# A change to a kernel

A Trainium2 kernel in raw Bass. Each change is traced through the code before it is run; then its result is given, and at the end why.

## The inputs

From the reference program:

~~~python
D_MODEL = 1024
BATCH = 1
SEQ = 512
DEPTH = 1
CHUNK = 64
EPS = 1e-6
ADA_PARTS = 6
M_HEADS = 4
M_HEAD_DIM = 256
M_WIDTH = M_HEADS * M_HEAD_DIM
CONV_WIDTH = 4
F_BIAS_LO = 3.0
F_BIAS_HI = 6.0
D_HEADS = 4
D_QK_DIM = 128
D_V_DIM = 2 * D_QK_DIM
D_QK_WIDTH = D_HEADS * 2 * D_QK_DIM
D_V_WIDTH = D_HEADS * D_V_DIM
Q_BLOCK = 128
IN_WIDTH = 2 * M_WIDTH + M_WIDTH + M_WIDTH + 2 * M_HEADS + 2 * D_QK_WIDTH + D_V_WIDTH + 2 * D_MODEL
P_HEADS = 8
N_KEYS = 128
N_EXPERTS = N_KEYS * N_KEYS
P_TOPK = 16
P_QUERY_DIM = 256
P_HALF = P_QUERY_DIM // 2
P_TOKEN_BLOCK = 128
kernel_name = "hybrid_mlstm_diffattn_peer_block"
_drawn_inputs = setup_inputs
def setup_inputs(seed: int = 0) -> dict:
    key = jax.random.key(seed)
    ks = jax.random.split(key, 26)
    f32 = jnp.float32
    def nrm(k, shape, scale):
        return jax.random.normal(k, shape, f32) * scale
    def gain(k, width):
        return 1.0 + nrm(k, (DEPTH, width), 0.05)
    f_bias = jnp.linspace(F_BIAS_LO, F_BIAS_HI, M_HEADS, dtype=f32)
    b_if = jnp.concatenate([nrm(ks[9], (DEPTH, M_HEADS), 0.1),
                            f_bias + nrm(ks[10], (DEPTH, M_HEADS), 0.1)], axis=-1)
    return {
        "x": nrm(ks[0], (BATCH, SEQ, D_MODEL), 1.0),
        "c": nrm(ks[1], (BATCH, D_MODEL), 1.0),
        "w_ada": nrm(ks[2], (DEPTH, D_MODEL, ADA_PARTS * D_MODEL), 0.5 * D_MODEL ** -0.5),
        "b_ada": nrm(ks[3], (DEPTH, ADA_PARTS * D_MODEL), 0.01),
        "g_pre_mix": gain(ks[4], D_MODEL),
        "g_post_mix": gain(ks[5], D_MODEL),
        "g_pre_ffn": gain(ks[6], D_MODEL),
        "g_post_ffn": gain(ks[7], D_MODEL),
        "w_in": nrm(ks[8], (DEPTH, D_MODEL, IN_WIDTH), D_MODEL ** -0.5),
        "b_if": b_if,
        "conv_w": nrm(ks[11], (DEPTH, CONV_WIDTH, 2 * M_WIDTH), CONV_WIDTH ** -0.5),
        "conv_b": nrm(ks[12], (DEPTH, 2 * M_WIDTH), 0.01),
        "m_head_gain": gain(ks[13], M_WIDTH),
        "lam_q1": nrm(ks[14], (DEPTH, D_QK_DIM), 0.1),
        "lam_k1": nrm(ks[15], (DEPTH, D_QK_DIM), 0.1),
        "lam_q2": nrm(ks[16], (DEPTH, D_QK_DIM), 0.1),
        "lam_k2": nrm(ks[17], (DEPTH, D_QK_DIM), 0.1),
        "d_head_gain": gain(ks[18], D_V_WIDTH),
        "w_br_m": nrm(ks[19], (DEPTH, M_WIDTH, D_MODEL), M_WIDTH ** -0.5),
        "w_br_d": nrm(ks[20], (DEPTH, D_V_WIDTH, D_MODEL), D_V_WIDTH ** -0.5),
        "w_out": nrm(ks[21], (DEPTH, D_MODEL, D_MODEL), D_MODEL ** -0.5),
        "w_query": nrm(ks[22], (DEPTH, D_MODEL, P_HEADS * P_QUERY_DIM), D_MODEL ** -0.5),
        "sub_keys": nrm(ks[23], (DEPTH, P_HEADS, 2, N_KEYS, P_HALF), P_HALF ** -0.5),
        "expert_u": nrm(ks[24], (DEPTH, N_EXPERTS, D_MODEL), D_MODEL ** -0.5),
        "expert_v": nrm(ks[25], (DEPTH, N_EXPERTS, D_MODEL), (P_HEADS * P_TOPK) ** -0.5),
    }
def setup_inputs(seed=0):
    import zlib
    import numpy as np
    out = dict(_drawn_inputs(seed))
    spreads = {}
    factors = {'g_post_ffn': 4.135, 'conv_b': 7.845}
    for name, (base, spread) in spreads.items():
        noise = np.random.default_rng([zlib.crc32(name.encode()), seed]).standard_normal(out[name].shape)
        drawn = base * np.exp(spread * noise) if base else spread * noise
        out[name] = jnp.asarray(drawn.astype(out[name].dtype))
    for name, factor in factors.items():
        out[name] = (out[name] * factor).astype(out[name].dtype)
    return out
~~~

## The kernel

This version passes the check below. Parts that the changes do not touch are left out, as marked.

~~~python
import math
from contextlib import ExitStack
import numpy as np
import concourse.bass as bass
from concourse import mybir
F32 = mybir.dt.float32
F32R = mybir.dt.float32r
U32 = mybir.dt.uint32
ALU = mybir.AluOpType
ACT = mybir.ActivationFunctionType
AX_X = mybir.AxisListType.X
P = 128
# ... lines 13 to 31 left out
C_DV, C_GM, C_GD = C_DQ + 2 * D, C_DQ + 3 * D, C_DQ + 4 * D
R_BADA, R_GPREMIX, R_GPOSTMIX, R_GPREFFN, R_GPOSTFFN, R_CONVB, R_C, NROWS_A = 0, 48, 56, 64, 72, 80, 96, 104
R_CONVW, R_MGAIN, R_DGAIN, NROWS_B = 0, 64, 72, 80
def wait(eng, sem, value):
    if isinstance(value, int) and value <= 0:
        return
    eng.wait_ge(sem, value)
def pairs(eng, count, peel, peel_last=False):
# ... lines 40 to 44 left out
    elif end > first:
        with eng.Fori(first, end) as it:
# ... lines 47 to 49 left out
def settled(eng, value):
    return value if isinstance(value, int) else eng.snap(value)
HBUF = 4
BEGUN, BEGUN_K = 2, 7
# ... lines 54 to 79 left out
def ada_columns(eng_sum, w_cols, silu_c, acc, step_done, count0, late=None):
    for k in range(KD):
        if late is not None and k == KD // 2:
# ... lines 83 to 90 left out
def head_block(nc, con, slots, A, x_src, hi, lo):
# ... lines 92 to 94 left out
    with Alloc(nc, "head") as al:
# ... lines 96 to 100 left out
        raw = al.sb("raw", [P, groups, KD, GC])
# ... lines 102 to 120 left out
        summed, meaned, powed, normed, act_normed, turned, modded, hi_done, lo_done, w_hi, w_lo = map(
            al.sem, ("summed", "meaned", "powed", "normed", "act_normed", "turned", "modded", "hi_done", "lo_done",
                     "w_hi", "w_lo"))
        block = al.block()
        def rows(eng, dst, r, src, n, sem):
            eng.dma_start(dst[r:r + n, :], src.rearrange("(r p) -> r p", p=P)).then_inc(sem, 16)
        @block.sync
        def _(sp):
# ... lines 129 to 151 left out
            sp.wait_ge(w_lo, 1)
# ... lines 153 to 169 left out
        def _(pe):
# ... lines 171 to 202 left out
            def begin(c, ks):
                cs = slice(c * P, (c + 1) * P)
                for k in ks:
                    pe.wait_ge(lo_done, k + 1)
                    for n, (a, m) in enumerate(((slots.whi, hi), (slots.whi, lo), (slots.wlo, hi))):
# ... lines 208 to 232 left out
            pe.wait_ge(w_lo, 1)
# ... lines 234 to 240 left out
        def _(act):
# ... lines 242 to 251 left out
            def keep_row(i):
# ... lines 253 to 255 left out
                act.activation(row[i % 2][:], ps_row[0:1, 0:GC], ACT.Copy).then_inc(row_kept, 1)
# ... lines 257 to 265 left out
            for t in range(NT // 2, NT):
                act.activation(x[:, t], x[:, t], ACT.Copy, scale=rstd[:, t:t + 1]).then_inc(act_normed, 1)
            def split_hi(s):
                act.wait_ge(slots.landed[s], 16)
                act.activation(slots.whi[s][:], slots.raw[s][:], ACT.Copy).then_inc(w_hi, 1)
# ... lines 271 to 289 left out
        def _(dve):
# ... lines 291 to 302 left out
            def split_lo(s):
                dve.wait_ge(w_hi, s + 1)
                dve.tensor_tensor(slots.wlo[s][:], slots.raw[s][:], as_f32(slots.whi[s][:]),
                                  ALU.subtract).then_inc(w_lo, 1)
# ... lines 307 to 350 left out
class Slots:
    def __init__(self, al):
        self.whi = self.wlo = None
        self.raw = [al.sb(f"raw{i}", [P, KD, GC]) for i in range(2)]
        self.landed = [al.sem(f"landed{i}") for i in range(2)]
        self.loads = 0
    def rounded(self, al):
        self.whi, self.wlo = [[al.sb(f"{n}{i}", [P, KD, GC], F32R) for i in range(2)] for n in ("whi", "wlo")]
def project_block(nc, tag, slots, sections, make, ada=None, following=None, before=1, parts=False, begun=(), begun_k=0, closing=None,
                  between=None, third_here=False, third_next=False):
    with Alloc(nc, tag) as al:
        raw, landed, base = slots.raw, slots.landed, 16 * slots.loads
        whi, wlo = slots.whi, slots.wlo
        ahead = before + int(parts)
# ... lines 365 to 367 left out
        w_hi, w_lo, units = al.sem("w_hi"), al.sem("w_lo"), al.sem("units")
# ... lines 369 to 383 left out
        pieces = [slice(k, k + 2) for k in range(0, KD, 2)] if parts else []
        block = al.block()
        @block.sync
        def _(sp):
            if between:
                between[2](sp)
            for kind, groups, load, operand, gb, ub, per in plan:
                for it in range(groups // 2):
                    for s in range(2):
                        if gb + it > 0 and not (third_here and gb + 2 * it + s == 2):
                            src = load(sp, it, s)
                            wait(sp, w_lo, gb + 2 * it + s - 1 - before)
# ... lines 396 to 401 left out
            if following:
                sp.wait_ge(w_lo, g0 - 1 - before)
                sp.dma_start(raw[0][:], following(sp, 0, 0)).then_inc(landed[0], 16)
            if ada and g0 == to_group:
                n = to_group - from_group - 1
                sp.wait_ge(acc_step, KD * n)
                col = ada0 * P + n * GC
                sp.dma_start(ada_w[:], w_ada[col // GC].rearrange("p (k n) -> p k n", k=KD)).then_inc(ada_in, 16)
            if following:
                sp.wait_ge(w_lo, g0 - before)
                sp.dma_start(raw[1][:], following(sp, 0, 1)).then_inc(landed[1], 16)
            if third_next:
                sp.wait_ge(w_lo, g0 + 1 - before)
                sp.dma_start(raw[0][:], following(sp, 1, 0)).then_inc(landed[0], 16)
        @block.gpsimd
        def _(pool):
            if between:
                between[3](pool)
            for kind, groups, load, operand, gb, ub, per in plan:
                for it in pairs(pool, groups // 2, gb == 0):
                    for s in range(2):
                        if isinstance(it, int) and gb + 2 * it + s < ahead:
                            continue
                        pool.wait_ge(w_hi, gb + 2 * it + s + 1 - before)
                        pool.tensor_tensor(wlo[s][:], raw[s][:], as_f32(whi[s][:]), ALU.subtract).then_inc(w_lo, 1)
            if following:
                pool.wait_ge(w_hi, g0 + 1 - before)
                pool.tensor_tensor(wlo[0][:], raw[0][:], as_f32(whi[0][:]), ALU.subtract).then_inc(w_lo, 1)
        @block.tensor
        def _(pe):
            def ada_sums(n, s):
                pe.wait_ge(acc_step, KD * (n + 1))
                for m in range(2):
                    mm = pe.matmul(ps_ada[:, bass.ds(2 * n + m, 1)],
                                   acc[s][:, m * P:(m + 1) * P], con.ones[:, 0:1], start=True, stop=True)
                mm.then_inc(summed_up, 1)
            for sec, (kind, groups, load, operand, gb, ub, per) in enumerate(plan):
                if between and between[0] == sec:
                    between[1](pe)
                for it in pairs(pe, groups // 2, gb == 0):
                    for s in range(2):
                        group = gb + 2 * it + s if isinstance(it, int) else KD
                        if group >= ahead:
                            pe.wait_ge(w_lo, gb + 2 * it + s + 1 - before)
                        xh, xl = operand(s)
                        for c in range(per):
                            b = (s * per + c) % 4
                            use = (ub + s * per + c) // 4 + it * (2 * per // 4)
                            wait(pe, freed[b], use)
                            ks = range(KD)
                            if group == 0 and c < len(begun):
                                ks = range(begun_k, KD)
                            for k in ks:
                                if parts and group == before and c == 0 and k % 2 == 0:
                                    if k < KD - 2:
                                        pe.wait_ge(part_lo, k // 2 + 1)
                                    else:
                                        pe.wait_ge(w_lo, 1)
                                if kind != "N":
                                    cs = slice(c * P, (c + 1) * P)
                                    ops = ((whi[s][:, k, cs], xh[:, k, :]), (whi[s][:, k, cs], xl[:, k, :]),
                                           (wlo[s][:, k, cs], xh[:, k, :]))
                                    out = bank[b][:]
                                else:
                                    ts = slice(c * P, (c + 1) * P)
                                    ops = ((xh[:, k, ts], whi[s][:, k, :]), (xh[:, k, ts], wlo[s][:, k, :]),
                                           (xl[:, k, ts], whi[s][:, k, :]))
                                    out = bank[b][:, 0:GC]
                                for n, (a, m) in enumerate(ops):
                                    mm = pe.matmul(out, a, m, start=(k == 0 and n == 0), stop=(k == KD - 1 and n == 2))
                            mm.then_inc(units, 1)
                            if ada and begun and from_group == 0 and group == 1 and c == 0:
                                ada_sums(0, 0)
                        if ada and from_group <= gb < to_group and not (begun and from_group == 0 and group == 0):
                            ada_sums(gb - from_group + 2 * it + s, s)
            if closing:
                pe.wait_ge(w_lo, g0 + 1 - before)
                for b in range(2):
                    pe.wait_ge(freed[b], u0 // 4)
                closing(pe, bank[0:2])
        def view(eng):
            for sec, (kind, groups, load, operand, gb, ub, per) in enumerate(plan):
                for it in pairs(eng, groups // 2, True, sec == len(plan) - 1):
                    for s in range(2):
                        first = ub + (2 * it + s) * per
# ... lines 487 to 501 stand in the diff
                            wait(eng, summed_up, n - 1)
                            ada_columns(eng, ada_w, con.silu_c, acc[s][:], acc_step, KD * n)
                        for c in range(per):
                            b = (s * per + c) % 4
                            yield sec, it, s, c, first + c, bank[b], freed[b]
        @block.vector
        def _(dve):
            if parts:
                dve.wait_ge(landed[before], base + 16)
            for n, part in enumerate(pieces):
                hi_sem, lo_sem = (part_hi, part_lo) if n < len(pieces) - 1 else (w_hi, w_lo)
                hi, lo, src = whi[before][:, part], wlo[before][:, part], raw[before][:, part]
                dve.tensor_copy(hi, src).then_inc(hi_sem, 1)
                dve.wait_ge(hi_sem, n + 1 if hi_sem is part_hi else 1)
                dve.tensor_tensor(lo, src, as_f32(hi), ALU.subtract).then_inc(lo_sem, 1)
            empty_vector(dve, view(dve), units)
            if ada:
                n = 2 * (to_group - from_group)
                dve.wait_ge(summed_up, to_group - from_group)
                dve.tensor_tensor(con.ada[:, ada0:ada0 + n], ps_ada[:, 0:n], con.cols_a[:, ada0:ada0 + n],
                                  ALU.add).then_inc(ada_done, 1)
                if ada0 + n == 6 * KD:
                    dve.wait_ge(ada_done, 1)
                    dve.scalar_tensor_tensor(out=con.scale_b[:], in0=con.ada[:, 32:40], scalar=1.0,
                                             in1=con.cols_a[:, R_GPREFFN:R_GPREFFN + 8], op0=ALU.add, op1=ALU.mult)
                    for dst, gain, gate in ((con.gate_a, R_GPOSTMIX, 16), (con.gate_b, R_GPOSTFFN, 40)):
# ... lines 528 to 533 stand in the diff
    v = columns(w)
    def load(sp, it, s):
        return v[:, :, bass.ds(settled(sp, col0 + it * 2 * GC + s * step), GC)]
    return load
BRANCH_K, OUT_K, NEXT_K = 6, 6, 2
def begin_branch(pe, c, ks, bank, slots, y_hi, y_lo):
    cs = slice(c * P, (c + 1) * P)
    for k in ks:
        ops = ((slots.whi, y_hi), (slots.whi, y_lo), (slots.wlo, y_hi))
        for n, (a, m) in enumerate(ops):
            pe.matmul(bank[c][:], a[0][:, k, cs], m[:, k, :], start=(k == 0 and n == 0), stop=False)
class Aside:
    GROUPS, UNITS = 4, 8
    def __init__(self, al, slots, load, hT, dst, bank):
        self.slots, self.load, self.hT, self.dst, self.bank = slots, load, hT, dst, bank
        self.base = 16 * slots.loads
        slots.loads += self.GROUPS // 2
        self.whi, self.wlo = slots.whi, slots.wlo
        self.hi_done, self.lo_done, self.unit_done, self.unit_kept = map(
            al.sem, ("aside_hi_done", "aside_lo_done", "unit_done", "unit_kept"))
    def loads(self, sp, following):
        for g in range(2, self.GROUPS + 2):
            wait(sp, self.lo_done, 2 * (g - 2))
            src = self.load(sp, g // 2, g % 2) if g < self.GROUPS else following(sp, 0, g % 2)
            sp.dma_start(self.slots.raw[g % 2][:], src).then_inc(self.slots.landed[g % 2], 16)
    def split_hi(self, act, g, part):
        ks = slice(part * KD // 2, (part + 1) * KD // 2)
        if part == 0:
            act.wait_ge(self.slots.landed[g % 2], self.base + 16 * (g // 2 + 1))
            wait(act, self.unit_done, 2 * (g - 1))
        act.activation(self.whi[g % 2][:, ks], self.slots.raw[g % 2][:, ks], ACT.Copy).then_inc(self.hi_done, 1)
    def split_lo(self, dve, g, part):
        ks = slice(part * KD // 2, (part + 1) * KD // 2)
        dve.wait_ge(self.hi_done, 2 * (g - 1) + part + 1)
        dve.tensor_tensor(self.wlo[g % 2][:, ks], self.slots.raw[g % 2][:, ks], as_f32(self.whi[g % 2][:, ks]),
                          ALU.subtract).then_inc(self.lo_done, 1)
    def products(self, pe, u, quarter):
        g, s, cs = u // 2, u // 2 % 2, slice(u % 2 * P, (u % 2 + 1) * P)
        if g > 0:
            pe.wait_ge(self.lo_done, 2 * (g - 1) + quarter // 2 + 1)
        if quarter == 0:
            wait(pe, self.unit_kept, u)
        for k in range(quarter * KD // 4, (quarter + 1) * KD // 4):
            for i, (a, m) in enumerate(((self.whi, self.hT[0]), (self.whi, self.hT[1]), (self.wlo, self.hT[0]))):
                mm = pe.matmul(self.bank[:], a[s][:, k, cs], m[:, k, :], start=(k == 0 and i == 0),
                               stop=(k == KD - 1 and i == 2))
        if quarter == 3:
            mm.then_inc(self.unit_done, 1)
    def keep(self, act, u):
        act.wait_ge(self.unit_done, u + 1)
        act.activation(self.dst[:, u], self.bank[:], ACT.Copy).then_inc(self.unit_kept, 1)
def mlstm_inputs_block(nc, con, slots, A, hT, qk, v, out_gate, gates, begun):
    w = A["w_in"][0]
    ROWS_OF = ((0, 0), (32, HEADS))
    g = {}
    def load_gates(sp):
        sp.wait_ge(g["zeroed"], 1)
        for at, col in ROWS_OF:
            sp.dma_start(g["raw"][:, :, at:at + HEADS],
                         columns(w)[:, :, C_IF + col:C_IF + col + HEADS]).then_inc(g["landed"], 16)
    def zero_gates(pool):
        pool.memset(g["raw"][:], 0.0).then_inc(g["zeroed"], 1)
    def gate_products(pe):
        pe.wait_ge(g["cut"], 2)
        for k in range(KD):
            ops = ((g["hi"], hT[0]), (g["hi"], hT[1]), (g["lo"], hT[0]))
            for n, (a, m) in enumerate(ops):
                mm = pe.matmul(g["bank"][0:32 + HEADS, :], a[:, k, :], m[:, k, :], start=(k == 0 and n == 0),
                               stop=(k == KD - 1 and n == 2))
        mm.then_inc(g["done"], 1)
    def make(al):
        acc = [al.sb(f"acc{i}", [P, T]) for i in range(2)]
        conv, silu_done = al.sem("conv"), al.sem("silu_done")
        g["raw"] = al.sb("gate_raw", [P, KD, 32 + HEADS])
        g["hi"], g["lo"] = [al.sb(f"gate_{n}", [P, KD, 32 + HEADS], F32R) for n in ("hi", "lo")]
        g["bank"] = al.ps("gate_bank", [P, T])
        for n in ("zeroed", "landed", "cut", "done"):
            g[n] = al.sem(f"gate_{n}")
        def vector(dve, units_of, units):
            dve.wait_ge(g["landed"], 32)
# ... lines 614 to 640 left out
        def scalar(act, units_of, units):
            for sec, it, s, c, u, bank, freed in units_of:
# ... lines 643 to 646 left out
                elif sec == 2:
# ... lines 648 to 652 left out
    project_block(nc, "proj_m", slots, [("T", 8, w_group(w, C_QK), op), ("N", 4, w_group(w, C_MV), op),
                                 ("T", 4, w_group(w, C_MO), op)], make,
                  following=w_group(w, C_GM), before=1, parts=True, begun=begun, begun_k=BEGUN_K,
                  ada=(con, A, 16, 8, 16), between=(2, gate_products, load_gates, zero_gates), third_here=True)
def mlstm_block(nc, con, slots, load, hT, sg, following, qk, v, out_gate, pre, y_hi, y_lo):
# ... lines 658 to 668 left out
    with Alloc(nc, "mlstm") as al:
# ... lines 670 to 694 left out
        def _(sp):
            aside.loads(sp, following)
        @block.scalar
        def _(act):
# ... lines 699 to 706 left out
            for h in range(H):
                act.wait_ge(gb_done, h + 1)
                act.activation(gb[:, h], ps_n[h][:], ACT.Copy).then_inc(gb_kept, 1)
# ... lines 710 to 713 left out
            for n in range(N + LATE):
# ... lines 715 to 724 left out
                for c in range(2):
                    for h in behind(n, 4 + c):
                        act.wait_ge(tmp_done, 2 * h + c + 1)
                        act.activation(y_hi[:, 2 * h + c], tmp[:, c], ACT.Copy).then_inc(hi_done, 1)
# ... lines 729 to 881 left out
def gated_branch_block(nc, tag, slots, load, y, sg, merged, following, begun, m_hl=None, ada=None, closing=None):
    done = {}
    def begin_output(pe, bank):
        pe.wait_ge(done["m_lo"], OUT_K)
        for t in range(2):
            for k in range(OUT_K):
                ops = ((m_hl[0], slots.whi), (m_hl[0], slots.wlo), (m_hl[1], slots.whi))
# ... lines 889 to 891 left out
    def make(al):
# ... lines 893 to 895 left out
        def vector(dve, units_of, units):
            for sec, it, s, c, u, bank, freed in units_of:
# ... lines 898 to 900 left out
                if m_hl is None:
# ... lines 902 to 918 left out
    return project_block(nc, tag, slots, [("T", 4, load, lambda s: y)], make, ada, following, begun=begun,
                         begun_k=BRANCH_K, closing=begin_output if m_hl else closing, parts=True, third_next=m_hl is not None)
def attention_inputs_block(nc, con, slots, A, hT, qk, v, begun):
    w = A["w_in"][0]
    def make(al):
# ... lines 924 to 929 left out
        def scalar(act, units_of, units):
            for sec, it, s, c, u, bank, freed in units_of:
                if sec == 0:
                    act.wait_ge(units, u + 1)
                    act.activation(qk[:, bass.ds(4 * it + 2 * s + c, 1), :],
                                   bank[:].rearrange("p (a t) -> p a t", a=1), ACT.Copy).then_inc(freed, 1)
# ... lines 936 to 939 left out
def attention_block(nc, con, slots, load, hT, sg, following, qk, v, y_hi, y_lo):
# ... lines 941 to 950 left out
    with Alloc(nc, "attn") as al:
# ... lines 952 to 968 left out
        def _(sp):
            aside.loads(sp, following)
# ... lines 971 to 1021 left out
        def _(act):
            def norm(n):
# ... lines 1024 to 1026 left out
                act.activation(awt[:, 0:w], ps_t[:, 0:w], ACT.Copy).then_inc(awt_done, 1)
# ... lines 1028 to 1033 left out
            for n in range(N + 3):
# ... lines 1035 to 1046 left out
                elif n in KEEP_AT:
                    aside.keep(act, KEEP_AT[n])
                for h, c in ended(n - 1):
                    act.wait_ge(tr_done, 2 * h + c + 1)
                    gain = con.cols_b[:, R_DGAIN + 2 * h + c:R_DGAIN + 2 * h + c + 1]
                    act.activation(y_hi[:, 2 * h + c], ps_y[:], ACT.Copy, scale=gain).then_inc(hi_done, 1)
# ... lines 1053 to 1112 left out
def finish_block(nc, con, slots, A, m_hl, y, x, late_w, x_src, x1, hi, lo, begun):
# ... lines 1114 to 1117 left out
    w_hi_of, w_lo_of = [[own[0], own[1], late[0], late[1]] for own, late in zip((slots.whi, slots.wlo), late_w)]
    cols = lambda g: slice(g * GC, (g + 1) * GC)
    tokens = lambda t: slice(t * P, (t + 1) * P)
    with Alloc(nc, "fin") as al:
        raw, landed, base = slots.raw, slots.landed, 16 * slots.loads
# ... lines 1123 to 1135 left out
        (w_hi, w_lo, units, sq_done, diag_done, spread, row_done, sum_done, ms_done, pow_done, x1_done, ss2_done,
         turner_done, turned, modded, high_done, low_done, back, h0_kept, stored) = map(al.sem, (
             "w_hi", "w_lo", "units", "sq_done", "diag_done", "spread", "row_done", "sum_done", "ms_done", "pow_done",
# ... lines 1139 to 1145 left out
        def _(sp):
            sp.wait_ge(w_lo, 1)
# ... lines 1148 to 1150 left out
            for s in range(2):
                sp.wait_ge(w_lo, 2 + s)
# ... lines 1153 to 1164 left out
        def _(pe):
            def unit(i):
                t, g = units_of[i]
                b = i % 4
                if g != 1:
                    wait(pe, w_lo, g)
                wait(pe, freed[b], i // 4)
                for k in range(OUT_K if i < len(begun) else 0, KD):
                    if i == 2 and k % 2 == 0:
                        pe.wait_ge(*((cut_lo, k // 2 + 1) if k < KD - 2 else (w_lo, 1)))
# ... lines 1175 to 1211 left out
            def first_queries(c, ks, some):
                cs = slice(c * P, (c + 1) * P)
                for k in ks:
                    for n, (a, m) in enumerate(((slots.whi, hi), (slots.whi, lo), (slots.wlo, hi))):
# ... lines 1216 to 1218 left out
            pe.wait_ge(w_lo, 4)
# ... lines 1220 to 1228 left out
        def _(act):
            def split_hi(n):
                act.wait_ge(landed[n % 2], base + 16 * (n // 2 + 1))
                dst = w_hi_of[n] if n < 4 else slots.whi[0]
                if n == 4:
                    act.wait_ge(units, units_of.index((3, 0)) + 1)
                act.activation(dst[:], raw[n % 2][:], ACT.Copy).then_inc(w_hi, 1)
            def keep_row(n):
                act.wait_ge(spread, n + 1)
                row = row_a if n < 2 else con.row_b
                act.activation(row[:, n % 2 * 512:(n % 2 + 1) * 512], ps_row[:], ACT.Copy).then_inc(row_done, 1)
# ... lines 1240 to 1258 left out
            for n, ks in enumerate(PIECES):
                act.activation(w_hi_of[1][:, ks], raw[1][:, ks],
                               ACT.Copy).then_inc(cut_hi if n < len(PIECES) - 1 else w_hi, 1)
            for i in range(U):
# ... lines 1263 to 1278 left out
                if U - 3 <= i < U - 1:
                    half = i - U + 3
                    act.wait_ge(back, half + 1)
                    act.activation(con.h0[:, half * 512:(half + 1) * 512], ps_x[:], ACT.Copy).then_inc(h0_kept, 1)
# ... lines 1283 to 1286 left out
        def _(dve):
# ... lines 1288 to 1293 left out
            def split_lo(n):
                dve.wait_ge(w_hi, n)
                dst, src = (w_lo_of[n], w_hi_of[n]) if n < 4 else (slots.wlo[0], slots.whi[0])
                dve.tensor_tensor(dst[:], raw[n % 2][:], as_f32(src[:]), ALU.subtract).then_inc(w_lo, 1)
# ... lines 1298 to 1334 left out
            for n, ks in enumerate(PIECES):
                dve.wait_ge(*((cut_hi, n + 1) if n < len(PIECES) - 1 else (w_hi, 1)))
                dve.tensor_tensor(w_lo_of[1][:, ks], raw[1][:, ks], as_f32(w_hi_of[1][:, ks]),
                                  ALU.subtract).then_inc(cut_lo if n < len(PIECES) - 1 else w_lo, 1)
# ... lines 1339 to 1379 left out
def mixer(nc, con, slots, A, hT, x1, begun):
# ... lines 1381 to 1410 left out
    with Alloc(nc, "fin_y") as af:
        y, x_rows = af.sb("y", [P, NT, D]), af.sb("x", [P, NT, D])
        late_w = [[af.sb(f"late_{n}{i}", [P, KD, GC], F32R) for i in range(2)] for n in ("whi", "wlo")]
# ... lines 1414 to 1423 left out
TD = T - P
# ... lines 1425 to 1428 left out
class Routing:
# ... lines 1430 to 1444 left out
    def search(self, dve, h, piece):
# ... lines 1446 to 1453 left out
        elif piece == 1:
# ... lines 1455 to 1458 left out
        elif piece == 2:
# ... lines 1460 to 1475 left out
def query_block(nc, con, slots, ring, A, hT, qry, keys, rt, uhi, ulo, cut_hi, cut_lo, begun):
    with Alloc(nc, "query") as al:
        raw, landed, base = slots.raw, slots.landed, 16 * slots.loads
        slots.loads += PH // 2
        whi, wlo = slots.whi, slots.wlo
# ... lines 1481 to 1485 left out
        keys_in, w_hi, w_lo, units, turned, keys_kept, scored = map(al.sem, (
            "keys_in", "w_hi", "w_lo", "units", "turned", "keys_kept", "scored"))
# ... lines 1488 to 1490 left out
        def _(sp):
# ... lines 1492 to 1494 left out
            for g in range(2, PH):
                wait(sp, w_lo, g - 2)
                sp.dma_start(raw[g % 2][:], load(sp, g // 2, g % 2)).then_inc(landed[g % 2], 16)
            for m in range(U_RING):
                sp.wait_ge(w_lo, PH - 2 + m // 2)
                ring.load_u(sp, A, m, m)
        @block.gpsimd
        def _(pool):
            for g in range(1, PH):
                pool.wait_ge(w_hi, g)
                pool.tensor_tensor(wlo[g % 2][:], raw[g % 2][:], as_f32(whi[g % 2][:]), ALU.subtract).then_inc(w_lo, 1)
        @block.tensor
        def _(pe):
            def group(g):
                s = g % 2
                if g > 0:
                    pe.wait_ge(w_lo, g)
                some = slice(2 * P, T) if g == 0 else slice(0, T)
                for c in range(2):
# ... lines 1514 to 1516 left out
                    for k in range(KD):
                        for a, m in ((whi, hT[0]), (whi, hT[1]), (wlo, hT[0])):
# ... lines 1519 to 1532 left out
            group(0)
# ... lines 1534 to 1538 left out
            for g in range(1, PH):
                group(g)
# ... lines 1541 to 1545 left out
        def _(act):
            def keep_scores(h):
                for q in range(2):
                    act.wait_ge(scored, 2 * h + q + 1)
                    wait(act, rt.searched, h - 1)
                    act.activation(rt.sc[h % 2][:, 4 * q:4 * q + 4, :], ps[2 * (h % 2) + q][:],
                                   ACT.Copy).then_inc(rt.kept, 1)
            for g in range(PH):
                if g + 1 < PH:
                    act.wait_ge(landed[(g + 1) % 2], base + 16 * ((g + 1) // 2 + 1))
                    wait(act, units, 2 * g)
                    act.activation(whi[(g + 1) % 2][:], raw[(g + 1) % 2][:], ACT.Copy).then_inc(w_hi, 1)
                for c in range(2):
                    b = (2 * g + c) % 4
                    act.wait_ge(units, 2 * g + c + 1)
                    act.activation(qry[:, 2 * g + c, :], bank[b][:], ACT.Copy).then_inc(freed[b], 1)
                if g > 0:
                    keep_scores(g - 1)
                if g == PH - 2:
                    act.wait_ge(ring.u_in[0], 16)
                    act.activation(uhi[0][:], ring.tile[0].rearrange("p (k n) -> p k n", k=KD), ACT.Copy).then_inc(cut_hi, 1)
# ... lines 1567 to 1578 left out
class Gathered:
# ... lines 1580 to 1583 left out
        self.gate, self.dots, self.raw, self.coef = [al.sb(n, [P, SLOTS]) for n in ("gate0", "dots", "raw", "coef")]
# ... lines 1585 to 1597 left out
    def weigh(self, act, r):
# ... lines 1599 to 1601 left out
        act.activation(self.coef[:, r:r + 1], self.raw[:, r:r + 1], ACT.Copy,
# ... lines 1603 to 1637 left out
RING = U_RING
G_RUN = 4 * 8 * G_TOK
def experts_block(nc, con, ring, hot, hot_all, stage, early, got, rt, A, hT, acts, gmat, x1, dst, vhi, vlo, cut_hi, cut_lo):
    u = A["expert_u"]
    with Alloc(nc, "xin") as al:
        raw, landed = ring.tile, ring.u_in
# ... lines 1644 to 1673 left out
        whi, wlo = [[al.sb(f"{n}{i}", [P, TD], F32R) for i in range(RING)] for n in ("whi", "wlo")]
# ... lines 1675 to 1695 left out
        def _(sp):
# ... lines 1697 to 1712 left out
            for n in range(NEXP):
# ... lines 1714 to 1716 left out
                elif n in LAST_FLUSH:
                    flush(N_HOT // G_STEPS - 1, 1, LAST_FLUSH.index(n))
                elif n == FIRST_LOADS:
# ... lines 1720 to 1723 left out
                elif n == FIRST_LOADS + 2:
# ... lines 1725 to 1757 left out
        def _(pe):
# ... lines 1759 to 1800 left out
            kinds = ((whi, vhi), (whi, vlo), (wlo, vhi))
# ... lines 1802 to 1822 left out
        def _(act):
            def cut(n):
                act.wait_ge(landed[n % U_RING], 16 * (n // U_RING + 1))
                wait(act, u_done, n - 1)
                act.activation(uhi[n % 2][:], cut_of[n % U_RING], ACT.Copy).then_inc(hi_done, 1)
            def rounded(n):
# ... lines 1829 to 1831 left out
                act.activation(vhi[s][:], v[s], ACT.Copy).then_inc(vhi_done, 1)
                act.wait_ge(wt_done, n + 1)
                act.activation(whi[s][:], wt[n % 2][:], ACT.Copy).then_inc(whi_done, 1)
# ... lines 1835 to 1847 left out
            def gates(gi, q):
                m = G_STEPS * gi + q
                for b in range(2):
# ... lines 1851 to 1854 left out
                    act.activation(stage[q // 8][:, :, t0:t0 + 4], ps_g[b].rearrange("p t i -> p i t"),
                                   ACT.Copy).then_inc(staged, 1)
# ... lines 1857 to 1893 left out
        def _(dve):
# ... lines 1895 to 1916 left out
            def route(tt, s):
# ... lines 1918 to 1932 left out
                elif s == 1:
                    where(lambda x: bpos[:, x, lo8], lambda x: best[:, x, lo8], c_of, tt, 4, PH)
                elif s == 2:
                    strike(c2_of, lambda x: best[:, x, lo8], c_of, tt, 5, PH)
                elif s == 3:
# ... lines 1938 to 1941 left out
                elif s == 4:
# ... lines 1943 to 1950 left out
                elif s == 5:
                    pair_ranks(tt)
                elif s in (6, 8):
# ... lines 1954 to 1958 left out
                elif s in (7, 9):
# ... lines 1960 to 2020 left out
            def weighted(n):
# ... lines 2022 to 2031 left out
                dve.tensor_tensor(wlo[s][:], wt[n % 2][:], as_f32(whi[s][:]), ALU.subtract).then_inc(wlo_done, 1)
            for n in range(NEXP):
# ... lines 2034 to 2046 left out
                elif n < N_ROUTE:
# ... lines 2048 to 2156 left out
~~~

## The check

Each version is built for the chip and then run in the instruction-level simulator with its race detector on. The run must end, and the outputs must be finite and agree with the reference within bounds. A version can fail by a data race, a semaphore race, a deadlock, NaN or inf, wrong values, a read of memory that it has not written, or a refusal by the build. The simulator fills memory that was never written with NaN and refuses most reads of bytes that still belong to an earlier tile. The race detector takes semaphore waits and drains, with what follows from them, as order. Queue order serves between TensorE's matmuls and transposes, except in the row-tile case below; on another engine it does not order a compute instruction's write after an earlier compute instruction's read, whatever the distance. It also counts as data races, when nothing orders them, two engines on one PSUM bank and 32-partition quadrant, reads included; two matmuls from different row tiles of one tiling mode into one bank and quadrant; and two Pool instructions in which different Q7 cores both read or both write the same 16 partitions, the cores being counted from each operand's start partition. A wait on an engine's compute instruction covers its earlier compute instructions. Most reads of SBUF or PSUM bytes last written under another tensor's name are refused, padding included.

## Change 1, to the kernel above

~~~diff
--- before.py
+++ after.py
@@ -487,15 +487,15 @@
                         last_group = isinstance(it, int) and gb + 2 * it + s + 1 == g0
                         ready = isinstance(it, int) and gb + 2 * it + s + 1 < ahead
                         group = gb + 2 * it + s if isinstance(it, int) else KD
-                        if eng is nc.vector and third_here and group == 0:
+                        if eng is nc.scalar and third_here and group == 0:
                             eng.wait_ge(landed[0], base + 32)
                             eng.wait_ge(units, per)
-                            eng.tensor_copy(whi[0][:], raw[0][:]).then_inc(w_hi, 1)
-                        elif eng is nc.vector and not ready and not (third_here and group == 1) and (following or not last_group):
+                            eng.activation(whi[0][:], raw[0][:], ACT.Copy).then_inc(w_hi, 1)
+                        elif eng is nc.scalar and not ready and not (third_here and group == 1) and (following or not last_group):
                             o = 1 - s
                             eng.wait_ge(landed[o], base + 16 * (gb // 2 + it + s + 1))
                             wait(eng, units, first)
-                            eng.tensor_copy(whi[o][:], raw[o][:]).then_inc(w_hi, 1)
+                            eng.activation(whi[o][:], raw[o][:], ACT.Copy).then_inc(w_hi, 1)
                         if ada and from_group <= gb < to_group and eng is nc.vector:
                             n = gb - from_group + 2 * it + s
                             eng.wait_ge(ada_in, 16 * (n + 1))
@@ -528,6 +528,8 @@
                         dve.tensor_tensor(dst[:], con.ada[:, gate:gate + 8], con.cols_a[:, gain:gain + 8], ALU.mult)
         @block.scalar
         def _(act):
+            if parts:
+                act.wait_ge(w_hi, 1)
             empty_scalar(act, view(act), units)
     return bank[0:2]
 def w_group(w, col0, step=GC):
~~~

### Trace

1. Hunk one, in `view(eng)`: both branches that round a landed group into `whi` move from `nc.vector` to `nc.scalar`, and `tensor_copy` becomes an ACT.Copy `activation`. It touches `raw`, `whi`, `landed`, `units` and `w_hi`. Hunk two adds `act.wait_ge(w_hi, 1)` under `if parts` before `empty_scalar`. No shape, index or bank changes.

2. Legality. The new operand is SBUF [P, KD, GC] fp32 into F32R on ScalarE. `split_hi` in the head does the same with `act.activation(slots.whi[s][:], slots.raw[s][:], ACT.Copy)`, so dtype and memory are legal. The Trainium skill's ScalarE page gives that engine a plain copy. No allocation grows.

3. Does ACT reach these lines? The generator runs only if the scalar emptier consumes `units_of`. The mLSTM and attention emptiers print such a loop; the gated branch's scalar emptier is left out. Nothing printed shows a missing trip.

4. First trips in `proj_m`: `before=1`, `parts=True`, so `ahead=2`, and `third_here=True`. At group 0 ACT now waits `w_hi >= 1`, `landed[0] >= base + 32`, `units >= per` (2), then writes `whi[0]` and raises `w_hi` to 2. Could this overwrite `whi[0]` while PE reads it? Group 0 has per = 2 units, both complete at `units >= 2`, and group 1 uses `whi[1]`. The overwrite is ordered.

5. Who raises `w_hi`? DVE raises it once, at the last of four pieces; ACT raises it afterwards. Could ACT's increment meet DVE's own wait for 1? The added wait puts ACT after DVE's increment, so `w_hi` goes 1 (DVE), 2, 3 and so on (ACT) in a fixed order. That count is closed by the new line.

6. Who raises `w_lo`? DVE's last piece does `dve.wait_ge(hi_sem, ... 1)` then `dve.tensor_tensor(lo, src, as_f32(hi), ALU.subtract).then_inc(lo_sem, 1)` with `lo_sem = w_lo`. This is intended as the increment to 1. Pool skips groups 0 and 1 and at group 2 does `pool.wait_ge(w_hi, 2)`, the subtract into `wlo[0]`, and `.then_inc(w_lo, 1)`, intended as the increment to 2.

7. What ordered those two increments before the change? The second `w_hi` increment came from a DVE copy placed after the DVE's last subtract. A wait on an engine's compute instruction covers its earlier compute instructions, so Pool's wait for 2 covered `w_lo` = 1.

8. What orders them now? ACT's `w_hi` = 2 depends on DVE's `w_hi` = 1, which precedes DVE's last subtract. It also depends on `units >= 2`. Do those units imply the low part? PE's group 0 takes no `w_lo` wait, since `group >= ahead` is false, and the part waits need `group == before`, which is group 1. So they imply nothing. The load of group 2 in this block is in left-out lines; in the printed general case, group 2 waits `w_lo >= 2-1-1 = 0`, which `wait` drops.

9. Follow PE at group 1, c = 0, k = 6: `pe.wait_ge(w_lo, 1)`. DVE's last subtract into `wlo[1][:, 6:8]` and Pool's subtract into `wlo[0]` are now unordered. If Pool finishes first, its increment makes `w_lo` 1 and PE goes on to read `wlo[1]`, k = 6 and 7, before the DVE write has landed. Two different increments can meet this wait.

10. Does a block without `third_here` escape? In `gated_branch_block` (`parts=True`, `before=1`, four groups, per 2), the copy of group 2 is at group 1: `landed[0] >= base + 32` and `units >= first = 2`. Those are still group 0's units only. Its Pool increment has the same gap unless left-out scalar lines add an order. In `proj_m` the copy precedes every yield of group 0, so the emptier's body cannot supply one.

11. Middle and last trips: at group g the copy waits for `units` of all earlier groups and writes the other slot; Pool at g + 1 waits for its `w_hi`. From group 3 on, earlier Pool increments are in Pool order. The final trip writes `whi[0]` for `following`, and Pool waits `g0 + 1 - before`. The counts agree, so no cycle appears.

12. Weighing: the counts would complete and normal timing would probably give right values, as the DVE piece is short. The fault is structural: `w_lo`'s first two increments, from DVE and Pool, lost their order, and PE's wait for 1 can be met by either. The unordered read of `wlo[1]` follows from that same wait. The forecast is a semaphore race on `w_lo` in `proj_m`.

Verdict before the run: it fails with a semaphore race (chance of passing: 12 in 100).

### Result

The version failed with a semaphore race.

~~~text
SemaphoreRace: Pool (I-544) increments semaphore 148:proj_m_w_lo from 1 to 2 and is not ordered after SP (I-489)'s wait for it >= 1, which can be met by DVE (I-1213) (incremented it to 1) and also by this update: on hardware the wait may pass after either.
~~~

## Trying a fix

Steps 8 and 9 found this: Pool (I-544) is the group 2 subtract raising `w_lo` to 2, and DVE (I-1213) the last part's. The waiter named is SP (I-489), group 3's load with 3-1-1 = 1, besides step 9's PE. ACT must follow DVE's `w_lo` increment.

~~~diff
--- before.py
+++ after.py
@@ -530,5 +530,5 @@
         def _(act):
             if parts:
-                act.wait_ge(w_hi, 1)
+                act.wait_ge(w_lo, 1)
             empty_scalar(act, view(act), units)
     return bank[0:2]
~~~

Pool's first increment needs ACT's `w_hi` = 2, which now follows DVE's `w_lo` = 1, so waits for 1 by SP, PE and ACT have one meaning. DVE's last subtract itself waits for `w_hi` >= 1, so that order survives. The same line serves the gated branches. No count or space changes. The remaining risk is an order or cycle in left-out emptier lines that the first message hid; it looks moderate. Chance of passing: 84 in 100.

The patched version passed the check.

The run confirms the repair for the check; it was not run on a chip. The patch cures the fault: ACT's first increment of `w_hi` now follows DVE's of `w_lo`, and the move to ACT stays. Given up is any overlap of ACT's whole loop in such a block, its first rounding included, with DVE's last subtract. The try's "must" is too strict: a wait for `w_lo` >= 1 on Pool, before its first increment, would give the same order. The cycle that the forecast feared in left-out emptier lines did not appear.

## Why change 1 failed

The deciding rule is the check's own: an increment that could meet a wait for at least a count in place of one that the wait counted is safe only when it is ordered after the wait, or after the increments that the wait counted. Before the change, DVE made the second `w_hi` increment itself after its last subtract, and a wait on an engine's compute instruction covers its earlier compute instructions.

A chip could give wrong values: the Trainium skill's architecture overview calls unsynced access by independent engines a real hazard. Normal timing probably hides it (not run).

The trace in hindsight. The forecast was right. Steps 7 and 8 decided it, and they hold: the second `w_hi` increment left DVE's queue, and `w_hi` = 1 precedes DVE's last subtract. Step 9 followed PE's wait for 1 at k = 6, while the message names one of SP's; both have the same two possible sources. The trace never evaluated SP's wait at group 3, nor the reload of `raw[1]` behind it, which DVE's subtract still reads. The second place, step 10's `gated_branch_block`, was not reported; the repaired line stands in `project_block` under `if parts`, so the patched version orders that block too. Steps 3, 8 and 10 touched left-out lines, and step 12's remark on timing was a guess.

To carry over. When a copy that raises one semaphore moves to another engine, check whether its old queue place also ordered a second semaphore raised by two engines, and evaluate every wait on that second semaphore, the DMA issuer's included.
